# A change to a kernel

A Trainium2 kernel in raw Bass. Each change is traced through the code before it is run; then its result is given, and at the end why.

## The inputs

From the reference program:

~~~python
D_MODEL = 1024
BATCH = 1
SEQ = 128
DEPTH = 2
DEC_BATCH = 1
DEC_SEQ = 512
PAST_LEN = 128
GRID_W = 64
HEAD_DIM = 64
N_Q_HEADS = 8
N_KV_HEADS = 2
Q_PER_KV = N_Q_HEADS // N_KV_HEADS
ATTN_W = N_Q_HEADS * HEAD_DIM
KV_W = N_KV_HEADS * HEAD_DIM
WINDOW = 128
BLOCK = 128
ATTN_SCALE = 0.125
ROPE_THETA = 10000.0
NEG = -1e30
RWKV_HEADS = 4
RWKV_W = RWKV_HEADS * HEAD_DIM
DECAY_RANK = 64
ICLR_RANK = 64
GATE_RANK = 128
SHIFT_WIDTH = 3
DECAY_SCALE = 0.6065306597126334
GN_EPS = 64e-5
RWKV_IN_W = 3 * RWKV_W + GATE_RANK + 2 * DECAY_RANK + 2 * ICLR_RANK
RWKV_SPLITS = (RWKV_W, 2 * RWKV_W, 3 * RWKV_W, 3 * RWKV_W + GATE_RANK,
               3 * RWKV_W + GATE_RANK + 2 * DECAY_RANK)
FNET_GROUPS = 4
FNET_W = FNET_GROUPS * HEAD_DIM
MIX_W = ATTN_W + RWKV_W + FNET_W
IN_W = ATTN_W + 2 * KV_W + RWKV_IN_W + FNET_W
IN_SPLITS = (ATTN_W, ATTN_W + KV_W, ATTN_W + 2 * KV_W, ATTN_W + 2 * KV_W + RWKV_IN_W)
D_FF = -(-8 * D_MODEL // (3 * 256)) * 256
RMS_EPS = 1e-6
~~~

The reference program's inputs, by name, type and shape:

~~~text
x_prompt: float32 [1, 128, 1024]
x_sample: float32 [1, 512, 1024]
cache_k: float32 [1, 2, 128, 2, 64]
cache_v: float32 [1, 2, 128, 2, 64]
state_rwkv: float32 [1, 2, 2, 4, 64, 64]
c: float32 [1, 1024]
c_ctx: float32 [1024]
w_ada: float32 [2, 1024, 6144]
b_ada: float32 [2, 6144]
norm_mix_g: float32 [2, 1024]
norm_ffn_g: float32 [2, 1024]
w_in: float32 [2, 1024, 2176]
w_out: float32 [2, 1024, 1024]
attn_sink: float32 [2, 8]
rwkv_shift_w: float32 [2, 3, 1152]
rwkv_w0: float32 [2, 2, 256]
rwkv_w_up: float32 [2, 2, 64, 256]
rwkv_a0: float32 [2, 2, 256]
rwkv_a_up: float32 [2, 2, 64, 256]
rwkv_g_up: float32 [2, 128, 256]
rwkv_k_k: float32 [2, 256]
rwkv_k_a: float32 [2, 256]
rwkv_r_k: float32 [2, 4, 64]
rwkv_ln_g: float32 [2, 256]
rwkv_ln_b: float32 [2, 256]
ffn_w_in: float32 [2, 1024, 5632]
ffn_w_out: float32 [2, 2816, 1024]
norm_final_g: float32 [1024]
~~~

## The kernel

This version passes the check below. Parts that the changes do not touch are left out, as marked.

~~~python
import math
import numpy as np
import concourse.bass as bass
from concourse import mybir
from contextlib import ExitStack
D = 1024
NC_ = 128
NL = 512
T = NL + NC_
DEPTH = 2
KT = D // 128
DFF = 2816
# ... lines 13 to 176 left out
    def __init__(self, sem, per_layer, primed=0):
        self.sem, self.per, self.made, self.primed = sem, per_layer, 0, primed
# ... lines 179 to 181 left out
    def upto(self, l, n):
        assert l * self.per + n + self.primed > 0
        return l * self.per + n + self.primed
# ... lines 185 to 190 left out
        self.eng, self.sem, self.n = eng, sem, 0
# ... lines 192 to 195 left out
def build(nc, I, O):
# ... lines 197 to 201 left out
    MUL, ADD, SUB, MAX = ALU.mult, ALU.add, ALU.subtract, ALU.max
    ctx = ExitStack()
    with ctx:
# ... lines 205 to 211 left out
        def sem(name):
            return ctx.enter_context(nc.semaphore(name))
# ... lines 214 to 218 left out
        with ExitStack() as states:
            MN, *St = [states.enter_context(nc.sbuf_tensor(n_, s_, f32)) for n_, s_ in (
# ... lines 221 to 234 left out
        cvec = sb("cvec", [128, 16])
# ... lines 236 to 252 left out
        with ExitStack() as small:
            kcT, ckv, kvout, s0in, BN1 = [small.enter_context(nc.sbuf_tensor(n_, s_, f32)) for n_, s_ in (
# ... lines 255 to 337 left out
        sq = ush[:, 4:6, :]
# ... lines 339 to 351 left out
        ps = [PS[:, i, :] for i in range(8)]
# ... lines 353 to 380 left out
        sq_ready = sig("sq_ready", 2 * KT)
        sq_used = sig("sq_used", 2 * (KT - 1))
# ... lines 383 to 405 left out
        s_ps, s_sb = sig("s_ps", NATT), sig("s_sb", 2 * NATT)
        nsink_ready = sig("nsink_ready", 1)
        p_exp = sig("p_exp", 2 * NATT)
        den_diag = sig("den_diag", NATT)
        pt_ps, pt_sb = sig("pt_ps", 2 * NATT), sig("pt_sb", 2 * NATT)
        pv_done = sig("pv_done", NATT)
        o_sb = sig("o_sb", NATT)
        mn_zero = sem("mn_zero")
        ctx_zero = sig("ctx_zero", 1)
        n2 = NPAIR
        s0_ps = sig("s0_ps", 4, primed=1)
        s0_sb = sig("s0_sb", 4)
        tok_ps, tok_sb = sig("tok_ps", n2), sig("tok_sb", n2)
        prod_ps, lp_sb, diag_sb, t0_sb = (sig(x_, n2) for x_ in ("prod_ps", "lp_sb", "diag_sb", "t0_sb"))
        xy_ps, xy_sb = sig("xy_ps", 6 * n2), sig("xy_sb", 6 * n2)
        p1_ps, p1_sb = sig("p1_ps", 5 * n2), sig("p1_sb", 5 * n2)
        ug_ps, ug_sb = sig("ug_ps", n2), sig("ug_sb", n2)
        qmn_ps, qmn_sb = sig("qmn_ps", n2), sig("qmn_sb", n2)
        nstep = sum(1 for g in GROUPS for s in chain_steps(g) if needs_state(s[5], s[2]))
        st_ps, st_sb = sig("st_ps", nstep), sig("st_sb", nstep)
        y_ps, y_sb = sig("y_ps", n2), sig("y_sb", n2)
        fin_ps, fin_sb, fin_st = sig("fin_ps", 1), sig("fin_sb", 1), sig("fin_st", 128)
        ysq_ready = sig("ysq_ready", 2)
        nsum_ready = sig("nsum_ready", 2)
        root_done = sig("root_done", 2)
        rms_inv = sig("rms_inv", 2)
        var_inv = sig("var_inv", 2)
        ft_done = sig("ft_done", 2)
        hid_sig = sig("hid_sig", NPLAIN)
        h_full = sig("h_full", KT)
        t_sum, t_high, t_split = sig("t_sum", 4), sig("t_high", 4), sig("t_split", 4)
        s_sum = sig("s_sum", 4 * NFAST)
        bh_ready, bl_ready = sig("bh_ready", 7 * NFAST), sig("bl_ready", 7 * NFAST)
        sp_done = sig("sp_done", 7 * NFAST)
        ps_copied = sig("ps_copied", 3 * NFAST)
        ps_taken = sig("ps_taken", 4 * NFAST)
# ... lines 442 to 448 stand in the diff
        def acc_item(name):
            i = ITEM_AT[name]
            return i, ps[i % 2], ps[2 + i % 2]
        def post_item(name):
            i = POST_AT[name]
            return i, ps[4 + 2 * (i % 2)], ps[5 + 2 * (i % 2)]
        def post_taken(e, l, name):
            i = POST_AT[name]
            e.wait_ge(post_free[i % 2].sem, post_free[i % 2].upto(l, i // 2 + 1))
        def taken(e, l, name):
            i = ITEM_AT[name]
            e.wait_ge(acc_free[i % 2].sem, acc_free[i % 2].upto(l, i // 2 + 1))
        def layer_before(e, l):
            for f in acc_free:
                e.wait_ge(f.sem, f.upto(l, 0))
        def unit_weights(l, u):
            _, ck, g, nk = UNITS[u]
            raw_w = chunk_at((l,) + ck)[:, 0:2 * nk * 128].rearrange("p (k c) -> p k c", k=nk)
            if u < 2:
                flat = h_lo[:, 4 * u:4 * u + 4, :].rearrange("p k t -> p (k t)")
                parts = [flat[:, nk * 128 * i:nk * 128 * (i + 1)].rearrange("p (k c) -> p k c", k=nk) for i in range(2)]
            elif u == NPROJ:
                parts = [rows_[:, 0:2, :].rearrange("p a t -> p (a t)")[:, 0:nk * 128].rearrange("p (k c) -> p k c", k=nk)
                         for rows_ in (row_lo[:, 13:15, :], in_lo[:, 4:6, :])]
            else:
                if u < NPROJ:
                    flat = (win0, win1)[u % 2].rearrange("p i c -> p (i c)")
                elif u == FFN0 + 2:
                    flat = wsplit
                elif u < FFN0 + 2 * NPLAIN:
                    flat = UNIT_AT[u % 2]
                else:
                    flat = F2_AT[(u - FFN0 - 2 * NPLAIN) % KT % 3]
                parts = [flat[:, nk * 128 * i:nk * 128 * (i + 1)].rearrange("p (k c) -> p k c", k=nk) for i in range(2)]
            return (l,) + ck, raw_w[:, :, 128 * g:128 * g + 128], parts[0], parts[1]
        def fast_slot(si, q):
# ... lines 485 to 501 left out
        def fast_in(q):
            first, second, left, right = slice(0, 4), slice(4, 8), slice(0, TH), slice(TH, T)
# ... lines 504 to 509 left out
        def params(e, l):
            e.wait_ge(par_ready.sem, par_ready.upto(l, 0))
            def prm(at, n, src):
                e.dma_start(prow[at:at + n, :], src.rearrange("(a p) -> a p", p=128)).then_inc(ld_prow[l], 16)
            prm(PR_ADA, 48, I["b_ada"][l])
            prm(PR_NMIX, 8, I["norm_mix_g"][l])
            prm(PR_NFFN, 8, I["norm_ffn_g"][l])
            for j in range(3):
                prm(PR_SHIFT + 9 * j, 9, I["rwkv_shift_w"][l, j])
            for d in range(2):
                prm(PR_W0 + 2 * d, 2, I["rwkv_w0"][l, d])
                prm(PR_A0 + 2 * d, 2, I["rwkv_a0"][l, d])
            prm(PR_KK, 2, I["rwkv_k_k"][l])
            prm(PR_KA, 2, I["rwkv_k_a"][l])
            prm(PR_RK, 2, I["rwkv_r_k"][l].rearrange("h d -> (h d)"))
            prm(PR_LNG, 2, I["rwkv_ln_g"][l])
            prm(PR_LNB, 2, I["rwkv_ln_b"][l])
        block = ctx.enter_context(nc.Block())
        @block.sync
        def _(e):
# ... lines 530 to 556 left out
            for n, (l, kind, i) in enumerate(CHUNKS):
# ... lines 558 to 564 left out
                if (kind, i) == ("f1", 0) and l + 1 < DEPTH:
                    params(e, l + 1)
# ... lines 567 to 577 left out
                def src(w, c0, n_):
                    return w[l, :, c0:c0 + n_].rearrange("(k p) c -> p k c", p=128)
# ... lines 580 to 583 left out
                    w_ = 256 if i < 4 else 128
                    e.dma_start(dst[:, :, 0:w_], src(I["w_in"], 768 + 256 * i, w_)).then_inc(done, 16)
                elif kind == "q":
                    for j in range(2):
                        for g in range(2):
                            e.dma_start(dst[:, :, 128 * j + 64 * g:128 * j + 64 * g + 64],
                                        src(I["w_in"], 128 * i + 64 * j + 256 * g, 64)).then_inc(done, 16)
                elif kind in ("k", "v", "fn"):
                    c0 = {"k": 512, "v": 640, "fn": 1920 + 128 * i}[kind]
                    e.dma_start(dst[:, :, 0:128], src(I["w_in"], c0, 128)).then_inc(done, 16)
                elif kind == "wo":
                    wo = I["w_out"]
                    c0 = 256 * i
                    for g in range(2):
                        e.dma_start(dst[64 * g:64 * g + 64, 0:4, :],
                                    wo[l, 256 * g:256 * g + 256, c0:c0 + 256].rearrange(
                                        "(k p) c -> p k c", p=64)).then_inc(done, 16)
                    e.dma_start(dst[:, 4:8, :], wo[l, 512:1024, c0:c0 + 256].rearrange(
                        "(k p) c -> p k c", p=128)).then_inc(done, 16)
                elif kind == "f1":
                    for g in range(2):
                        e.dma_start(dst[:, :, 128 * g:128 * g + 128],
                                    src(I["ffn_w_in"], DFF * g + 128 * i, 128)).then_inc(done, 16)
                else:
                    a, b = PARTS[i // 4]
                    c0 = 256 * (i % 4)
                    e.dma_start(ring[:, sl, 0:(b - a) * 256].rearrange("p (k c) -> p k c", k=b - a),
                                I["ffn_w_out"][l, 128 * a:128 * b, c0:c0 + 256].rearrange(
                                    "(k p) c -> p k c", p=128)).then_inc(done, 16)
            e.wait_ge(sp_done.sem, sp_done.upto(DEPTH - 1, 7 * NFAST))
            e.dma_start(grow, I["norm_final_g"].partition_broadcast(128)).then_inc(ld_grow, 16)
            for t in range(5):
                e.wait_ge(y_act if t % 2 else y_dve, t // 2 + 1)
                dst = O["y_s"][0, 128 * t:128 * t + 128, :] if t < 4 else O["y_p"][0]
                e.dma_start(dst, xo[:, t, :]).then_inc(y_stored, 16)
            e.wait_ge(y_stored, 80)
# ... lines 620 to 631 stand in the diff
                def weight_low(u):
                    _, raw_w, hi, lo = unit_weights(l, u)
                    e.wait_ge(wh_ready.sem, wh_ready.upto(l, u + 1))
                    nc.gpsimd.tensor_tensor(lo, raw_w, hi, SUB).then_inc(wl_ready(), 1)
                weight_low(0)
                weight_low(1)
                if l == 0:
                    e.dma_start(masks[:, :, :], I["t_masks"]).then_inc(ld_tab, 16)
                    e.dma_start(lvl[:, :, :, :], I["t_lvl"]).then_inc(ld_tab, 16)
                    e.dma_start(attmask[:, :], I["t_attmask"]).then_inc(ld_tab, 16)
                    e.dma_start(reset[:, :], I["t_reset"]).then_inc(ld_tab, 16)
                layer_before(e, l)
                nc.gpsimd.memset(raw[:, :, 0:1], 0.0)
                nc.gpsimd.memset(raw[:, :, 513:514], 0.0)
                nc.gpsimd.memset(raw[:, :, 642:643], 0.0).then_inc(pads_zero(), 1)
                for u in range(2, UNIT_OF[("q", 2)]):
                    weight_low(u)
                e.wait_ge(ld_rope.sem, ld_rope.upto(l, 16))
                for r in range(5):
                    weight_low(UNIT_OF[("q", 2)] + r)
                    dst = qt[:, r, 0:NL] if r < 4 else kt[:, 0:NL]
                    e.wait_ge(rot_raw.sem, rot_raw.upto(l, r + 1))
                    nc.gpsimd.tensor_tensor(dst, raw[:, r % 2, 0:NL], rope[:, 0, :], MUL).then_inc(rot_cos(), 1)
                weight_low(NPROJ - 1)
                taken(e, l, ("kvT", 0))
                e.dma_start(O["new_k"][0, l].rearrange("s h d -> s (h d)"), kvout[:, :]).then_inc(kv_stored(16), 16)
                e.dma_start(O["new_v"][0, l].rearrange("s h d -> s (h d)"), vtok[:, 512:640]).then_inc(kv_stored(16), 16)
                e.wait_ge(conv_out.sem, conv_out.upto(l, 9))
                e.wait_ge(acc_ready.sem, acc_ready.upto(l, ITEM_AT[("w", 0, 0)] + 1))
                for t in range(2):
                    nc.gpsimd.tensor_scalar(rate[t], ush[:, 2 + t, :], par[:, PR_KK + t:PR_KK + t + 1], None,
                                            MUL).then_inc(kk_raw(), 1)
                for t in range(2):
                    own.after(nc.gpsimd.tensor_tensor(bon[t], ush[:, t, :], ush[:, 2 + t, :], MUL))
                    nc.gpsimd.tensor_scalar(bon[t], bon[t], par[:, PR_RK + t:PR_RK + t + 1], None,
                                            MUL).then_inc(rk_prod(), 1)
# ... lines 668 to 687 left out
                state_in(0)
                by_r_and_rate(0)
                unit_diagonals(0)
                state_in(1)
                for g in range(1, 4):
                    unit_diagonals(g)
                e.wait_ge(fin_sb.sem, fin_sb.upto(l, 1))
                for t in range(2):
                    for d in range(2):
                        for g in range(2):
                            e.dma_start(O["new_s"][0, l, d, 2 * t + g],
                                        stout[:, t, d, 64 * g:64 * g + 64]).then_inc(fin_st(16), 16)
                unit_diagonals(4)
                def add_squares(la, which, k):
                    e.wait_ge(sq_ready.sem, sq_ready.upto(la, which * KT + k + 1))
                    nc.gpsimd.tensor_tensor(sq[:, 1, :], sq[:, 1, :], sq[:, 0, :], ADD).then_inc(sq_pair(), 1)
                for u in range(NPROJ, FFN0):
                    weight_low(u)
                    k = u - NPROJ - 2
                    if k in PAIR_ENDS:
                        add_squares(l, 1, k)
                e.wait_ge(fin_st.sem, fin_st.upto(l, 128))
                e.wait_ge(kv_stored.sem, kv_stored.upto(l, 32))
                for u in range(FFN0, NUNIT):
                    weight_low(u)
                    k = u - (NUNIT - KT) - 2
                    if k in PAIR_ENDS:
                        add_squares(l + 1, 0, k)
        @block.tensor
        def _(e):
            mm = nc.tensor.matmul
            tr = nc.tensor.transpose
            e.wait_ge(ld_const, 16 * 3)
            tr(ps[6][:, 0:16], crow, ident[0:16, 0:16]).then_inc(xT_ps, 1)
            for t in range(5):
                e.wait_ge(ld_x[t], 16)
# ... lines 724 to 730 stand in the diff
                    last.then_inc(xT_ps, 1)
            e.wait_ge(c_ready, 3)
            def quarters(out, w, k, n, v):
                for c in range(4):
                    last = mm(out[32 * c:32 * c + 32, 0:QW], w, v[:, QW * c:QW * c + QW], start=(k == 0), stop=(k == n - 1))
                return last
            def spread(lat, cx, v):
                for at, n, c in ((0, QW, 0), (QW, QW, 1), (2 * QW, QW, 2), (3 * QW, NL - 3 * QW, 3), (NL, NC_, 3)):
                    w = mats[:, 5 + c, :]
                    out = cx[:, at - NL:at - NL + n] if at >= NL else lat[:, at:at + n]
                    last = mm(out, w, v[:, at - QW * c:at - QW * c + n], start=True, stop=True)
                return last
            for l in range(DEPTH):
                def begin(name):
                    i, lat, cx = acc_item(name)
                    e.wait_ge(acc_free[i % 2].sem, acc_free[i % 2].upto(l, i // 2))
                    return lat, cx
                def chunk(name, of=None):
                    key = (l if of is None else of,) + name
                    landed(e, key)
                    return chunk_at(key)
                def both(lat, cx, w, k, n, v):
# ... lines 753 to 759 stand in the diff
                def pair_part(which, k):
                    if k < KT - 2 and k not in PAIR_ENDS:
                        return
                    la = l if which else l + 1
                    if k in PAIR_ENDS:
                        e.wait_ge(sq_pair.sem, sq_pair.upto(l, (0 if which else 3) + k // 2 + 1))
                        quarters(ps[5], onesD[:, 0:32], k - 1, KT, sq[:, 1, :]).then_inc(sq_used(2), 2)
                    else:
                        norm_part(la, which, k)
                def last_part(k):
                    if k in PAIR_ENDS:
                        e.wait_ge(sq_pair.sem, sq_pair.upto(l, 3 + k // 2 + 1))
                    else:
                        e.wait_ge(sq_ready.sem, sq_ready.upto(DEPTH, k + 1))
                    if k in PAIR_ENDS or k >= KT - 2:
                        for at, c0, step in ((0, 0, 128), (128, NL, 0)):
                            for c in range(4):
                                last = mm(ps[5][32 * c:32 * c + 32, at:at + 128], onesD[:, 0:32],
                                          sq[:, k % 2, c0 + step * c:c0 + step * c + 128],
                                          start=(k == 1 and at == 0), stop=(k == KT - 1), skip_group_check=True)
                        last.then_inc((sq_used if k < KT - 1 else nsum_ready).sem, 2 if k in PAIR_ENDS else 1)
                    if k >= 1:
                        e.wait_ge(xo_sb, k)
                    for t in range(5):
                        out = ps[4 + 2 * (k % 2)][:, 128 * t:128 * t + 128] if t < 4 else ps[7][:, 0:128]
                        last = tr(out, x[:, k, 128 * t:128 * t + 128], ident)
                    last.then_inc(xo_ps, 1)
                def warm(n):
                    for _ in range(n):
                        mm(ps[6][:, 0:256], ident, mats[:, 0:2, :], start=True, stop=True)
                def inverse(which):
                    lat, cx = begin(("inv", which))
                    if l == 0 and which == 0:
                        lat, cx = FIRST_INV
                    e.wait_ge(rms_inv.sem, rms_inv.upto(l, which + 1))
                    spread(lat, cx, rot[:, 0:QW]).then_inc(acc_ready(), 1)
                def ada_rows(j, la):
                    if j >= 2:
                        e.wait_ge(mrow_sb.sem, mrow_sb.upto(la, j - 1))
                    bank = ps[6 + j % 2]
                    w = [chunk(("ada", 2 * j + i), la)[:, 0:2048].rearrange("p (k c) -> p k c", k=KT) for i in range(2)]
# ... lines 801 to 806 left out
                def ada_cols(j, la):
                    e.wait_ge(mrow_sb.sem, mrow_sb.upto(la, j + 1))
                    bank, at = (ps[4], 8 * ADA_BLOCK[j]) if j < 4 else (ps[5], 8 * j)
                    last = mm(bank[:, at:at + 8], mrow[:, :],
                              ident.rearrange("p (g s) -> p g s", g=4)[:, :, 0:2], start=True, stop=True)
                    last.then_inc(mcol_ps(), 1)
# ... lines 813 to 840 left out
                        last.then_inc(acc_ready(), 1)
                def first_two(u):
                    on_high = [(k, p) for k in range(KT) for p in (0, 1)]
                    on_low = [(k, 2) for k in range(KT)]
                    unit(u, on_high, 3 * KT)
                    unit(u + 1, on_high, 3 * KT)
                    unit(u, on_low, 3 * KT, len(on_high))
                    unit(u + 1, on_low, 3 * KT, len(on_high))
                def whole(u):
                    nk = UNITS[u][3]
                    unit(u, [(k, p) for k in range(nk) for p in range(3)], 3 * nk)
                def product(si, q):
                    n, w_hi, w_lo = fast_slot(si, q)
                    v_hi, v_lo, _ = fast_in(q)
                    bank = ps[5] if q in (A12, S1_, S4_) else ps[6 + si % 2]
                    e.wait_ge(bl_ready.sem, bl_ready.upto(l, 7 * si + q + 1))
                    if si == 0 and q in T_AT:
                        e.wait_ge(t_split.sem, t_split.upto(l, T_AT[q] + 1))
                    if q == A11 and si >= 2:
                        e.wait_ge(ps_taken.sem, ps_taken.upto(l, 4 * (si - 1)))
                    if q == A12 and si >= 1:
                        e.wait_ge(ps_taken.sem, ps_taken.upto(l, 4 * (si - 1) + 3))
                    if q in (S2_, S3_, S4_):
                        e.wait_ge(ps_copied.sem, ps_copied.upto(l, 3 * si + {S2_: 1, S3_: 2, S4_: 3}[q]))
                    if q in (S1_, A22):
                        e.wait_ge(ps_taken.sem, ps_taken.upto(l, 4 * si + {S1_: 1, A22: 2}[q]))
                    for k in range(4):
                        for p in range(3):
                            last = mm(bank[:, 0:TH], (w_lo if p == 1 else w_hi)[:, k, :],
                                      (v_lo if p == 2 else v_hi)[:, k, :],
                                      start=(q in (A11, A12, S1_) and k == 0 and p == 0),
                                      stop=(k == 3 and p == 2), skip_group_check=True)
                    last.then_inc(sp_done(), 1)
                def small():
                    e.wait_ge(ld_prow[l], 16 * 15)
                    lat, cx = begin(("small", 0))
# ... lines 877 to 883 stand in the diff
                            ada_cols(0, l)
                        if k == 3:
                            small()
                    ada_rows(1, l)
                    inverse(0)
                    ada_cols(1, l)
                    warm(8)
                else:
                    small()
                def swap(r):
                    if r >= 2:
                        e.wait_ge(swap_read.sem, swap_read.upto(l, r - 1))
                    e.wait_ge(rot_raw.sem, rot_raw.upto(l, r + 1))
                    mm(ps[6 + r % 2][:, :], swapm, raw[:, r % 2, 0:NL], start=True, stop=True).then_inc(swap_ps(), 1)
                if l > 0:
                    warm(4)
                if l > 0:
                    inverse(0)
                warm(4)
                if l > 0:
                    first_two(0)
                else:
                    for k0 in (0, KT // 2):
                        on_high = [(k, p) for k in range(k0, k0 + KT // 2) for p in (0, 1)]
                        on_low = [(k, 2) for k in range(k0, k0 + KT // 2)]
                        unit(0, on_high, 3 * KT, 3 * k0)
                        unit(1, on_high, 3 * KT, 3 * k0)
                        if k0 == 0:
                            ada_rows(2, l)
                            ada_rows(3, l)
                            e.wait_ge(h_scaled.sem, h_scaled.upto(l, KT // 2))
                            ada_cols(2, l)
                        unit(0, on_low, 3 * KT, 3 * k0 + KT)
                        if k0 == 0:
                            ada_cols(3, l)
                        unit(1, on_low, 3 * KT, 3 * k0 + KT)
                ada_rows(4, l)
                for m in range(2, 9):
                    whole(UNIT_OF[("rw", m)])
                    if m % 2 == 0:
                        ada_cols(3 + m // 2, l)
                    if m % 2 == 1:
# ... lines 926 to 998 left out
                ada_cols(8, l)
# ... lines 1000 to 1005 left out
                ada_cols(9, l)
# ... lines 1007 to 1009 left out
                ada_cols(10, l)
                ada_rows(11, l)
                lora_rows("a", 1)
                ada_cols(11, l)
                def attention(first, last_pair, items_before):
                    for q_ in range(2):
                        e.wait_ge(acc_free[q_].sem, acc_free[q_].upto(l, (items_before + 1 - q_) // 2))
                    def scores(m):
# ... lines 1018 to 1021 left out
                        for kind, t, nt in key_runs(b):
                            w = 128 * nt
                            for g in range(2):
                                r = slice(64 * g, 64 * g + 64)
# ... lines 1026 to 1071 left out
                rows_of = (slice(0, 64), slice(64, 128))
# ... lines 1073 to 1076 left out
                def recurrence(first, last_group, items_before, pairs_before):
                    for q_ in range(2):
                        e.wait_ge(acc_free[q_].sem, acc_free[q_].upto(l, (items_before + 1 - q_) // 2))
                    e.wait_ge(o_sb.sem, o_sb.upto(l, pairs_before))
                    halves = [(hd, ck, rows_of[ck], rows_of[1 - ck]) for hd in range(2) for ck in range(2)]
                    def products(g, n):
# ... lines 1083 to 1085 left out
                        tiles = [(hd, rows_of[hd], rows_of[ck], rows_of[1 - ck],
                                  slice(128 * t + 64 * ck, 128 * t + 64 * ck + 64)) for ck in range(2) for hd in range(2)]
# ... lines 1088 to 1095 left out
                    def token_tiles(g, n):
# ... lines 1097 to 1102 left out
                        c = slice(128 * t, 128 * t + 128)
# ... lines 1104 to 1118 left out
                    for g in range(first, last_group):
# ... lines 1120 to 1173 left out
                        for n, (p, ht, d, t) in enumerate(group):
                            e.wait_ge(ug_sb.sem, ug_sb.upto(l, base + n + 1))
                            quads = [(rows_of[hd], hd, ps[2 * p + ck], rows_of[ck], slice(64 * hd, 64 * hd + 64))
# ... lines 1177 to 1260 left out
                for m in range(2, KT):
                    unit(NPROJ + m, early + late, 3 * KT)
                    pair_part(1, m - 2)
                    if ahead and m == 3:
                        ada_cols(0, ahead)
                        ada_rows(1, ahead)
                    if ahead and m == 5:
                        ada_cols(1, ahead)
                        ada_rows(2, ahead)
                pair_part(1, KT - 2)
                if ahead:
                    ada_cols(2, ahead)
                    ada_rows(3, ahead)
                else:
                    warm(4)
                pair_part(1, KT - 1)
                warm(3)
                inverse(1)
                warm(4)
                first_two(FFN0)
                if ahead:
                    ada_cols(3, ahead)
                for u in range(FFN0 + 2, FFN0 + 2 * NPLAIN):
                    whole(u)
                for part in range(len(PARTS)):
                    for si in fast_pairs(part):
                        for q in range(7):
                            product(si, q)
                    for m in range(KT):
                        whole(UNIT_OF[("f2", m, part)])
                        if part == len(PARTS) - 1 and m > 0:
                            if ahead:
                                pair_part(0, m - 1)
                            else:
                                last_part(m - 1)
                if ahead:
                    warm(4)
                    pair_part(0, KT - 1)
                else:
                    last_part(KT - 1)
            e.wait_ge(root_done.sem, root_done.upto(DEPTH, 1))
            mm(ps[5][:, 256:260], rot[:, 0:128], mats[:, 5:9, 0], start=True, stop=True)
            mm(ps[5][:, 260:261], rot[:, 128:256], mats[:, 5, 0:1], start=True, stop=True).then_inc(rcol_ps, 1)
# ... lines 1304 to 1320 stand in the diff
                act(sq[:, k % 2, :], x[:, k, :], ACT.Square).then_inc(sq_ready() if l < DEPTH else sq_ready.sem, 1)
            def load_root_table():
                act(root_table[:, :], eps[:, 0:1], ACT.Sqrt)
            def norm_root(l, which):
                e.wait_ge(nsum_ready.sem, nsum_ready.upto(l, which + 1))
                act(rot[:, 0:QW], ps[5][:, 0:QW], ACT.Sqrt, bias=eps[:, 0:1]).then_inc(
                    root_done(), 1)
            def norm_shift(l, which):
                dst = h_hi if which else in_hi
                for k in range(KT):
                    e.wait_ge(h_scaled.sem, h_scaled.upto(l, which * KT + k + 1))
                    for s, (a, b) in enumerate(STREAMS):
# ... lines 1333 to 1339 stand in the diff
                    e.wait_ge(acc_ready.sem, acc_ready.upto(l, i + 1))
# ... lines 1341 to 1348 stand in the diff
                    act(par[:, :], lat[:, 0:NPR], ACT.Copy).then_inc(free(), 1)
                    taken(e, l, ("small", 0))
                    act(omka[:, :], par[:, PR_KA:PR_KA + 2], ACT.Copy, scale=-1.0, bias=1.0).then_inc(par_ready(), 1)
                def weight_high(u, of=None):
                    name = UNITS[u][0]
                    if name[0] == "f2":
                        _, m, part = name
                        if m == 0:
                            e.wait_ge(bl_ready.sem, bl_ready.upto(l, 7 * fast_pairs(part)[-1] + S4_ + 1))
                        elif m < 3:
                            e.wait_ge(sp_done.sem, sp_done.upto(l, 7 * (fast_pairs(part)[-1] + 1)))
                        else:
                            e.wait_ge(acc_ready.sem, acc_ready.upto(l, ITEM_AT[("f2", m - 3, part)] + 1))
                    elif u >= 2 and u != FFN0 + 2:
                        e.wait_ge(acc_ready.sem, acc_ready.upto(l, ITEM_AT[UNITS[u - 2][0]] + 1))
                    key, raw_w, hi, lo = unit_weights(l if of is None else of, u)
                    landed(e, key)
                    act(hi, raw_w, ACT.Copy).then_inc(wh_ready(), 1)
                if l == 0:
                    weight_high(0)
                    weight_high(1)
                norm_shift(l, 0)
                e.wait_ge(pads_zero.sem, pads_zero.upto(l, 1))
                def ada_rows(j, la):
                    e.wait_ge(ada_done.sem, ada_done.upto(la, 2 * j + 2))
                    e.wait_ge(mcol_ps.sem, mcol_ps.upto(la, j))
                    act(mrow[:, :], ps[6 + j % 2][:, 0:128], ACT.Copy).then_inc(mrow_sb(), 1)
                for m in range(9):
                    weight_high(m + 2)
                    free, lat, cx = ready(("rw", m))
                    if m >= 2:
                        e.wait_ge(conv_out.sem, conv_out.upto(l, m - 1))
                    act(raw[:, m % 2, 1:TH + 1], lat[:, 0:TH], ACT.Copy)
                    act(raw[:, m % 2, TH + 1:NL + 1], cx[:, 0:NL - TH], ACT.Copy)
                    act(raw[:, m % 2, NL + 2:T + 2], cx[:, NL - TH:TH], ACT.Copy)
                    w1 = par[:, PR_SHIFT + 9 + m:PR_SHIFT + 10 + m]
# ... lines 1385 to 1459 left out
                for t in range(2):
                    e.wait_ge(kk_raw.sem, kk_raw.upto(l, t + 1))
                    act(rate_sq[t], rate[t], ACT.Square).then_inc(kk_sq(), 1)
# ... lines 1463 to 1566 left out
                for t in range(2):
                    post_taken(e, l, ("mean", t))
                    act(e01[:, t, :], ush[:, 2 + t, :], ACT.Square).then_inc(ysq_ready(), 1)
# ... lines 1570 to 1579 left out
                for k in range(KT):
# ... lines 1581 to 1585 left out
                    norm_square(l, 1, k)
# ... lines 1587 to 1658 left out
                for part in range(len(PARTS)):
# ... lines 1660 to 1674 left out
                        e.wait_ge(hid_split.sem, hid_split.upto(l, NPLAIN + si))
                        product_copy(si, S2_, E2, own_x)
                        block_ahead(si, S2_, 5)
                        product_copy(si, S1_, G5[:, :], ps[5])
                        block_ahead(si, S1_, 5)
                        if ends:
                            weight_high(f2)
                        block_ahead(si, S3_, 5)
                        block_ahead(si, S4_, 5)
                        left_or_right_silu(si, 3, E2)
                        block_ahead(si, A22, 5)
                    pair_high(si, tile)
                    weight_high(f2 + 1)
                    if final:
                        load_root_table()
                    for m in range(KT):
                        if m + 2 < KT:
                            weight_high(f2 + m + 2)
                        elif final and ahead:
                            weight_high(m + 2 - KT, ahead)
                        if final:
                            taken(e, l, ("f2", m, part))
                            norm_square(l + 1, 0, m)
                    if not final:
                        for n in range(5):
                            block_high(FAST[part + 1], n)
            e.wait_ge(nsum_ready.sem, nsum_ready.upto(DEPTH, 1))
            act(rot[:, 0:256], ps[5][:, 0:256], ACT.Sqrt, bias=eps[:, 0:1]).then_inc(root_done.sem, 1)
            e.wait_ge(rcol_sb, 1)
            e.wait_ge(xo_sb, KT)
            for t in (1, 3):
                act(xo[:, t, :], xo[:, t, :], ACT.Copy, scale=rcol[:, t:t + 1]).then_inc(y_act, 1)
        @block.vector
        def _(e):
            own = Own(e, dve_own)
            V = nc.vector
# ... lines 1711 to 1721 stand in the diff
                g = par[:, (PR_NMIX, PR_NFFN)[which]:(PR_NMIX, PR_NFFN)[which] + 8][:, k].unsqueeze(2).to_broadcast(
                    [128, k.stop - k.start, 2])
                V.scalar_tensor_tensor(gain[:, which, k, :], mod[:, n + k.start:n + k.stop, :], 1.0, g,
                                       ADD, MUL).then_inc(gain_ready(), 1)
                e.wait_ge(gain_ready.sem, gain_ready.upto(l, 3 if which else part + 1))
            def mod_half(l, part):
                e.wait_ge(mcol_ps.sem, mcol_ps.upto(l, 2 * part + 2))
                for at in (4 * part, 8 + 4 * part):
                    own.after(V.tensor_tensor(mod[:, at:at + 4, :],
                                              ps[4][:, 2 * at:2 * at + 8].rearrange("p (m s) -> p m s", s=2),
                                              par[:, PR_ADA + at:PR_ADA + at + 4].unsqueeze(2).to_broadcast([128, 4, 2]),
                                              ADD))
                gains(l, 0, part)
            def norm_inverse(l, which):
                e.wait_ge(root_done.sem, root_done.upto(l, which + 1))
                V.reciprocal(rot[:, 0:QW], rot[:, 0:QW]).then_inc(rms_inv(), 1)
            def norm_scale(l, which, tiles, low=True):
                i, lat, cx = acc_item(("inv", which))
                e.wait_ge(acc_ready.sem, acc_ready.upto(l, i + 1))
                first = l == 0 and which == 0
                if first:
                    lat, cx = FIRST_INV
                for k in tiles:
                    for s, (a, b) in enumerate(STREAMS):
                        last = V.scalar_tensor_tensor(h[:, k, a:b], x[:, k, a:b], gain[:, which, k, s:s + 1],
                                                      (lat[:, :], cx[:, 0:NC_])[s], MUL, MUL)
                    last.then_inc(h_scaled(), 1)
                if tiles[-1] == KT - 1:
                    e.wait_ge(h_scaled.sem, h_scaled.upto(l, which * KT + KT))
                    if not first:
                        e.sem_inc(acc_free[i % 2](), 1)
                if low:
                    for k in tiles:
                        low_part(l, which, k)
            def low_part(l, which, k):
                hi, lo = (h_hi, h_lo) if which else (in_hi, in_lo)
                e.wait_ge(h_ready.sem, h_ready.upto(l, which * KT + k + 1))
                for s, (a, b) in enumerate(STREAMS):
# ... lines 1760 to 1766 stand in the diff
                    e.wait_ge(acc_ready.sem, acc_ready.upto(l, i + 1))
                    return acc_free[i % 2], lat, cx
                layer_before(e, l)
                def row_copy(j):
                    e.wait_ge(ada_done.sem, ada_done.upto(l, 2 * j + 2))
                    if j >= 1:
                        e.wait_ge(mcol_ps.sem, mcol_ps.upto(l, j))
                    V.tensor_copy(mrow[:, :], ps[6 + j % 2][:, 0:128]).then_inc(mrow_sb(), 1)
                if l == 0:
                    row_copy(0)
                    free, lat, cx = ready(("small", 0))
                    V.tensor_copy(par[:, :], lat[:, 0:NPR]).then_inc(free(), 1)
                    taken(e, l, ("small", 0))
                    V.tensor_scalar(omka[:, :], par[:, PR_KA:PR_KA + 2], -1.0, 1.0, MUL, ADD).then_inc(par_ready(), 1)
                    norm_inverse(l, 0)
                    row_copy(1)
                    e.wait_ge(par_ready.sem, par_ready.upto(l, 1))
                    mod_half(l, 0)
                    e.wait_ge(acc_ready.sem, acc_ready.upto(l, ITEM_AT[("inv", 0)] + 1))
                    e.sem_inc(acc_free[ITEM_AT[("inv", 0)] % 2](), 1)
                    norm_scale(l, 0, range(KT // 2))
                    row_copy(2)
                    row_copy(3)
                    mod_half(l, 1)
                    norm_scale(l, 0, range(KT // 2, KT))
                else:
                    norm_inverse(l, 0)
                    e.wait_ge(par_ready.sem, par_ready.upto(l, 1))
                    mod_half(l, 0)
                    mod_half(l, 1)
                    norm_scale(l, 0, range(KT))
                for m in range(9):
                    taken(e, l, ("rw", m))
                    wl = par[:, PR_SHIFT + m:PR_SHIFT + m + 1]
                    wr = par[:, PR_SHIFT + 18 + m:PR_SHIFT + 19 + m]
                    r_ = raw[:, m % 2, :]
# ... lines 1803 to 1958 left out
                def recurrence(first, last_group):
                    for g in range(first, last_group):
# ... lines 1961 to 2007 left out
                        for n, (p, ht, d, t) in enumerate(group):
                            e.wait_ge(qmn_ps.sem, qmn_ps.upto(l, base + n + 1))
                            c = slice(128 * t, 128 * t + 128)
# ... lines 2011 to 2021 left out
                        for i, (p, ht, d, t, hf, ck) in enumerate(steps):
# ... lines 2023 to 2035 left out
                            c = slice(128 * t, 128 * t + 128)
# ... lines 2037 to 2082 left out
                def turned(k):
                    e.wait_ge(ld_grow, 16)
                    e.wait_ge(xo_ps, k + 1)
                    c = slice(128 * k, 128 * k + 128)
# ... lines 2087 to 2101 left out
                def plain_gate(i):
                    free, lat, cx = ready(("gate", i))
                    e.wait_ge(hid_sig.sem, hid_sig.upto(l, i + 1))
                    e.sem_inc(free(), 1)
# ... lines 2106 to 2227 left out
def tables():
# ... lines 2229 to 2264 left out
    for g in range(2):
        o = slice(HD * g, HD * g + HD)
# ... lines 2267 to 2302 left out
~~~

## The check

Each version is built for the chip and then run in the instruction-level simulator with its race detector on. The run must end, and the outputs must be finite and agree with the reference within bounds. A version can fail by a data race, a semaphore race, a deadlock, NaN or inf, wrong values, a read of memory that it has not written, or a refusal by the build. The simulator fills memory that was never written with NaN and refuses most reads of bytes that still belong to an earlier tile. The race detector takes semaphore waits and drains, with what follows from them, as order. Queue order serves between TensorE's matmuls and transposes, except in the row-tile case below; on another engine it does not order a compute instruction's write after an earlier compute instruction's read, whatever the distance. It also counts as data races, when nothing orders them, two engines on one PSUM bank and 32-partition quadrant, reads included; two matmuls from different row tiles of one tiling mode into one bank and quadrant; and two Pool instructions in which different Q7 cores both read or both write the same 16 partitions, the cores being counted from each operand's start partition. A wait on an engine's compute instruction covers its earlier compute instructions. Most reads of SBUF or PSUM bytes last written under another tensor's name are refused, padding included.

## Change 1, to the kernel above

~~~diff
--- before.py
+++ after.py
@@ -442,7 +442,8 @@
         g_sig = sig("g_sig", 2 * NFAST)
         right_ready = sig("right_ready", NFAST)
         hid_high = sig("hid_high", NFAST)
-        xT_ps, xT_sb, c_ready = sem("xT_ps"), sem("xT_sb"), sem("c_ready")
+        xT_ps, c_ready = sem("xT_ps"), sem("c_ready")
+        xT_sb, sq_first = [[sem(f"{n_}{q_}") for q_ in range(2)] for n_ in ("xT_sb", "sq_first")]
         ld_grow, xo_ps, xo_sb, rcol_ps, rcol_sb = (sem(x_) for x_ in ("ld_grow", "xo_ps", "xo_sb", "rcol_ps", "rcol_sb"))
         y_dve, y_act, y_stored = sem("y_dve"), sem("y_act"), sem("y_stored")
         dve_own, pool_own = sem("dve_own"), sem("pool_own")
@@ -620,12 +621,12 @@
         @block.gpsimd
         def _(e):
             own = Own(e, pool_own)
-            params(e, 0)
             nc.gpsimd.memset(eps[:, 0:1], RMS_EPS).then_inc(mn_zero, 1)
             nc.gpsimd.memset(eps[:, 1:2], 1e-12).then_inc(mn_zero, 1)
             nc.gpsimd.memset(eps[:, 2:3], GN_EPS).then_inc(mn_zero, 1)
             nc.gpsimd.memset(ones[:, :], 1.0).then_inc(mn_zero, 1)
             nc.gpsimd.memset(csil[:, :, :], 0.0).then_inc(mn_zero, 1)
+            params(e, 0)
             e.wait_ge(mn_zero, 5)
             e.wait_ge(xT_ps, 11)
             for l in range(DEPTH):
@@ -724,7 +725,7 @@
                 for g in range(2):
                     n = 2 * t + g
                     if n >= 2:
-                        e.wait_ge(xT_sb, n - 1)
+                        e.wait_ge(xT_sb[g], t)
                     for k in range(4):
                         last = tr(ps[4 + n % 2][:, 128 * k:128 * k + 128],
                                   xin[:, t, 512 * g + 128 * k:512 * g + 128 * k + 128], ident)
@@ -753,7 +754,10 @@
                     mm(lat[:, :], w, v[:, 0:NL], start=(k == 0), stop=(k == n - 1))
                     return mm(cx[:, 0:NC_], w, v[:, NL:T], start=(k == 0), stop=(k == n - 1))
                 def norm_part(la, which, k):
-                    e.wait_ge(sq_ready.sem, sq_ready.upto(la, which * KT + k + 1))
+                    if la == 0 and which == 0:
+                        e.wait_ge(sq_first[k % 2], k // 2 + 1)
+                    else:
+                        e.wait_ge(sq_ready.sem, sq_ready.upto(la, which * KT + k + 1))
                     done = sq_used if k < KT - 1 else nsum_ready
                     quarters(ps[5], onesD[:, 0:32], k, KT, sq[:, k % 2, :]).then_inc(
                         done(), 1)
@@ -877,7 +881,8 @@
                     tr(lat[:, 0:NPR], prow[:, :], ident[0:NPR, 0:NPR]).then_inc(acc_ready(), 1)
                 if l == 0:
                     ada_rows(0, l)
-                    e.wait_ge(xT_sb, 10)
+                    e.wait_ge(xT_sb[0], 5)
+                    e.wait_ge(xT_sb[1], 5)
                     for k in range(KT):
                         norm_part(0, 0, k)
                         if k == 1:
@@ -1304,17 +1309,13 @@
         @block.scalar
         def _(e):
             act = nc.scalar.activation
-            e.wait_ge(mn_zero, 5)
-            e.wait_ge(xT_ps, 1)
-            act(cvec[:, :], ps[6][:, 0:16], ACT.Copy).then_inc(c_ready, 1)
             e.wait_ge(c_ready, 1)
             act(csil_s[:, :], cvec[:, 0:16], ACT.Sigmoid).then_inc(c_ready, 1)
-            for n in range(10):
-                t, g = n // 2, n % 2
-                e.wait_ge(xT_ps, n + 2)
-                c = slice(128 * t, 128 * t + 128)
-                act(x[:, 4 * g:4 * g + 4, c], ps[4 + n % 2][:, :].rearrange("p (k t) -> p k t", k=4),
-                    ACT.Copy).then_inc(xT_sb, 1)
+            for t in range(5):
+                e.wait_ge(xT_ps, 2 * t + 2)
+                act(x[:, 0:4, 128 * t:128 * t + 128], ps[4][:, :].rearrange("p (k t) -> p k t", k=4),
+                    ACT.Copy).then_inc(xT_sb[0], 1)
+            e.wait_ge(mn_zero, 5)
             def norm_square(l, which, k):
                 if k >= 2:
                     e.wait_ge(sq_used.sem, sq_used.upto(l, which * (KT - 1) + k - 1))
@@ -1333,7 +1334,8 @@
                         last = act(dst[:, k, a:b], h[:, k, a:b], ACT.Identity,
                                    bias=mod[:, 24 * which + k, s:s + 1])
                     last.then_inc(h_ready(), 1)
-            e.wait_ge(xT_sb, 10)
+            for q_ in range(2):
+                e.wait_ge(xT_sb[q_], 5)
             for l in range(DEPTH):
                 def ready(name):
                     i, lat, cx = acc_item(name)
@@ -1341,8 +1343,10 @@
                     return acc_free[i % 2], lat, cx
                 layer_before(e, l)
                 if l == 0:
-                    for k in range(KT):
-                        norm_square(0, 0, k)
+                    for k in range(0, KT, 2):
+                        if k >= 2:
+                            e.wait_ge(sq_used.sem, sq_used.upto(0, k - 1))
+                        act(sq[:, 0, :], x[:, k, :], ACT.Square).then_inc(sq_first[0], 1)
                 norm_root(l, 0)
                 if l > 0:
                     free, lat, cx = ready(("small", 0))
@@ -1711,11 +1715,17 @@
             for s in signals.values():
                 if s.primed:
                     e.sem_inc(s.sem, s.primed)
+            e.wait_ge(xT_ps, 1)
+            V.tensor_copy(cvec[:, :], ps[6][:, 0:16]).then_inc(c_ready, 1)
+            e.wait_ge(mn_zero, 5)
             e.wait_ge(c_ready, 2)
-            e.wait_ge(mn_zero, 5)
             V.tensor_tensor(csil[:, :, 0:2].rearrange("p k s -> p s k"), cvec[:, 0:16].rearrange("p (s k) -> p s k", s=2),
                             csil_s.rearrange("p (s k) -> p s k", s=2), MUL).then_inc(c_ready, 1)
             V.tensor_tensor(eye64[:, :], ident[:, 0:64], ident[:, 64:128], ADD)
+            for t in range(5):
+                e.wait_ge(xT_ps, 2 * t + 3)
+                V.tensor_copy(x[:, 4:8, 128 * t:128 * t + 128],
+                              ps[5][:, :].rearrange("p (k t) -> p k t", k=4)).then_inc(xT_sb[1], 1)
             def gains(l, which, part=0):
                 k = slice(0, KT) if which else slice(4 * part, 4 * part + 4)
                 n = 24 * which + 8
@@ -1760,7 +1770,13 @@
                     last = V.scalar_tensor_tensor(lo[:, k, a:b], h[:, k, a:b], mod[:, 24 * which + k, s:s + 1],
                                                   hi[:, k, a:b], ADD, SUB)
                 last.then_inc(hl_ready(), 1)
-            e.wait_ge(xT_sb, 10)
+            for q_ in range(2):
+                e.wait_ge(xT_sb[q_], 5)
+            for k in range(1, KT, 2):
+                if k >= 2:
+                    e.wait_ge(sq_used.sem, sq_used.upto(0, k - 1))
+                V.tensor_tensor(sq[:, 1, :], x[:, k, :], x[:, k, :], MUL).then_inc(sq_first[1], 1)
+            e.sem_inc(sq_ready(KT), KT)
             for l in range(DEPTH):
                 def ready(name):
                     i, lat, cx = acc_item(name)
~~~

### Trace

1. The hunks in order.
   - Semaphores: `xT_sb` becomes two semaphores, and `sq_first` is a new pair.
   - Pool: `params(e, 0)` moves behind the five memsets (`eps`, `ones`, `csil`, `prow`).
   - TensorE: `ps[4 + n % 2]` reuse waits on `xT_sb[g]` at `t`.
   - TensorE: `norm_part` for layer 0, which 0, waits on `sq_first[k % 2]`.
   - TensorE: the `xT_sb` 10 wait becomes two waits of 5.
   - ScalarE: the `cvec` copy leaves, only the `ps[4]` half of `x` is copied, and the `mn_zero` wait comes later.
   - ScalarE: both `xT_sb` halves are waited for.
   - ScalarE: only the even squares, into `sq[:, 0, :]`.
   - VectorE: gains the `cvec` copy from `ps[6]` and the `ps[5]` half of `x`.
   - VectorE: gains the odd squares into `sq[:, 1, :]` and a `sem_inc` of 8 on `sq_ready`, all ahead of its layer loop.

2. `cvec` and `c_ready`. TensorE writes `ps[6][:, 0:16]` and raises `xT_ps` to 1. VectorE waits for 1, copies, and c_ready becomes 1. ScalarE waits for 1, runs Sigmoid into `csil_s`, and c_ready becomes 2. VectorE waits for `mn_zero` 5 and `c_ready` 2, writes `csil`, and c_ready becomes 3. TensorE waits for 3 before it writes `ps[6]` in `ada_rows(0, l)`. The VectorE read of its own `cvec` stands behind c_ready 2, whose chain contains the copy's own increment. `ident` for `eye64` is covered through TensorE's `e.wait_ge(ld_const, 16 * 3)` and `xT_ps`. This chain closes.

3. Pool move. `params` waits `par_ready.upto(l, 0)`, which is the primed value. VectorE gives it in `e.sem_inc(s.sem, s.primed)` before any wait that the diff prints. The memsets ahead of it wait for nothing. The later start of `prow` loading is met by `e.wait_ge(ld_prow[l], 16 * 15)`. No cycle arises here.

4. Transpose evacuation. Group n=2t+g raises `xT_ps` to n+2. ScalarE waits 2t+2 (2, 4, 6, 8, 10) and reads `ps[4]`. VectorE waits 2t+3 (3, 5, 7, 9, 11) and reads `ps[5]`. TensorE at n=2 (t=1, g=0) waits `xT_sb[0]` 1, which is the copy of n=0. At n=3 it waits `xT_sb[1]` 1, and at n=9 `xT_sb[1]` 4, the copy of n=7. Each bank is written only after its one reader has finished. The PSUM page of the Trainium skill asks for ordering by bank and quadrant, and these waits give it. The two readers use different banks, and VectorE and ScalarE may both read PSUM.

5. Could a square read an `x` half that has not landed? k=4 on ScalarE reads the VectorE half, and k=1 on VectorE reads the ScalarE half. Both engines wait 5 on both `xT_sb` semaphores first. The VectorE read-after-write on its own half also stands behind its own semaphore, as the Vector engine page of the Trainium skill requires.

6. The `sq` slots. ScalarE at k=2 waits sq_used 1, at k=4 waits 3 and at k=6 waits 5. VectorE at k=3 waits 2, at k=5 waits 4 and at k=7 waits 6. The count k-1 means parts 0 to k-2 are done, so the slot's previous reader is finished. TensorE waits `sq_first[k % 2]` at k//2+1: 1, 1, 2, 2, 3, 3, 4, 4. The numbers match. `V.tensor_tensor` takes `x[:, k, :]` twice, one start quadrant in SBUF, which is legal.

7. `sq_ready`. Its first eight increments of layer 0 now come as one VectorE `sem_inc` of 8. Later waits for which=1 ask for 8+k+1, so they still need ScalarE's k+1 increments from `norm_square(l, 1, k)`. No printed wait in layer 0 asks for 1 to 8 any more. The sequencer may post the 8 before the last square has completed, but the readers of those squares use `sq_first`. No early pass results.

8. Does the VectorE square loop fit with what TensorE does between norm parts? TensorE in layer 0 runs `ada_rows(0, l)`, then `for k in range(KT): norm_part(0, 0, k)`, with `ada_cols(0, l)` under `if k == 1:` and `small()` under `if k == 3:`.
   - k=0: waits sq_first[0] 1, sq_used becomes 1.
   - k=1: waits sq_first[1] 1, sq_used becomes 2.
   - Still k=1: `ada_cols(0, l)` begins with `e.wait_ge(mrow_sb.sem, mrow_sb.upto(la, j + 1))`, that is one `mrow_sb` increment beyond the primed value.

9. Who raises `mrow_sb` first? On VectorE `row_copy(0)` does, through `V.tensor_copy(mrow[:, :], ...).then_inc(mrow_sb(), 1)`. It stands inside `for l in range(DEPTH)`, after the new loop. The ScalarE `ada_rows` also raises it, but its definition comes after `norm_root(l, 0)`, which waits `nsum_ready`. TensorE posts `nsum_ready` only at norm part k=7. ScalarE therefore cannot supply the first increment either.

10. VectorE by hand in the new loop.
   - k=1: no wait, sq_first[1] becomes 1.
   - k=3: waits sq_used 2, met after TensorE's part 1, sq_first[1] becomes 2.
   - k=5: waits sq_used 4, which needs norm parts 2 and 3.
   TensorE is held at `ada_cols(0, l)` after part 1, so sq_used stays at 2. VectorE never reaches `row_copy(0)`, so `mrow_sb` never rises.

11. Can another engine break this? ScalarE does k=0, then k=2 after sq_used 1, then waits at k=4 for sq_used 3 and stops too. Pool raises neither semaphore in its printed lines and has other work. The old code kept all eight squares on ScalarE, so VectorE was free to run `row_copy(0)` while the parts went on. `sq_used` could be satisfied early only if it were primed, but `upto` adds the primed value to every wait. The same holds for `mrow_sb`. The cycle stands: TensorE waits for VectorE's `row_copy(0)`, VectorE's k=5 square waits for TensorE's parts 2 and 3.

12. Remaining places. The `mn_zero` wait on ScalarE still precedes the first use of `eps[:, 0:1]` in `norm_root`. Sigmoid reads `cvec` only among the printed operands. `sq[:, 1, :]` is next written by ScalarE in layer 0, behind `nsum_ready` and so behind VectorE's last square. None of these yields an earlier fault.

13. Weighing. The copies, banks and slot counts close with their waits. The cycle of step 10 is independent of timing, because each queue is in program order and both waits lack any other source. It is met at the start of layer 0, before any output is stored, and no race was found ahead of it. The forecast is a hang of TensorE, VectorE and ScalarE.

Verdict before the run: it deadlocks (chance of passing: 3 in 100).

### Result

The version deadlocked.

~~~text
DeadlockException: Deadlock detected!
simulate(): machine quiescent with 56 timeline(s) still parked — deadlock:
  core 0 I-1081: parked on SemWait { wait: SyncWait { sync_type: semaphore, id: 141, ant_name: Some("mrow_sb"), wait_mode: sem_ge_imm, wait_value: Some(1), wait_reg: None }, receive_overhead_ns: 29 }
  core 0 I-18203: parked on SemWait { wait: SyncWait { sync_type: semaphore, id: 135, ant_name: Some("sq_used"), wait_mode: sem_ge_imm, wait_value: Some(3), wait_reg: None }, receive_overhead_ns: 8 }
[cut]
~~~

## Trying a fix

Steps 8 to 11 found it: `mrow_sb` 1 is TensorE's wait in `ada_cols(0, l)`, `sq_used` 3 ScalarE's at k=4; VectorE's wait for 4 is presumably in the cut part. The repair must put `row_copy(0)` ahead of the odd squares that wait on `sq_used`.

~~~diff
--- before.py
+++ after.py
@@ -1773,9 +1773,4 @@
             for q_ in range(2):
                 e.wait_ge(xT_sb[q_], 5)
-            for k in range(1, KT, 2):
-                if k >= 2:
-                    e.wait_ge(sq_used.sem, sq_used.upto(0, k - 1))
-                V.tensor_tensor(sq[:, 1, :], x[:, k, :], x[:, k, :], MUL).then_inc(sq_first[1], 1)
-            e.sem_inc(sq_ready(KT), KT)
             for l in range(DEPTH):
                 def ready(name):
@@ -1791,4 +1786,9 @@
                 if l == 0:
                     row_copy(0)
+                    for k in range(1, KT, 2):
+                        if k >= 2:
+                            e.wait_ge(sq_used.sem, sq_used.upto(0, k - 1))
+                        V.tensor_tensor(sq[:, 1, :], x[:, k, :], x[:, k, :], MUL).then_inc(sq_first[1], 1)
+                    e.sem_inc(sq_ready(KT), KT)
                     free, lat, cx = ready(("small", 0))
                     V.tensor_copy(par[:, :], lat[:, 0:NPR]).then_inc(free(), 1)
~~~

`row_copy(0)` needs only `ada_rows(0, l)`, which TensorE runs before part 0. Then `ada_cols(0, l)` passes, parts 2 and 3 raise `sq_used` to 4, and the remaining squares alternate with their parts. `small()` needs no result of the squares beyond the primed `acc_free`. All counts stay, and `sq_ready` still gets its 8 before VectorE's `h_scaled`. The remaining risk is a race in left-out lines that the hang hid. Chance of passing: 86 in 100.

The patched version passed the check.

The run confirms that the cycle is gone and that no further fault showed; it does not test each moved line alone, and the patched version was not run on a chip. That `ada_rows(0, l)` raises `ada_done` for `row_copy(0)`, and that `acc_free` is primed, stand in left-out lines, so the try took both on trust. It is a cure: the split work stays, but the k=1 square no longer overlaps `ada_rows(0, l)`. The cause's "must put `row_copy(0)` ahead" is too strong: k=3 needs `sq_used` 2, so a place before k=5 would do.

## Why change 1 failed

The deciding rule comes from the code: each queue meets its waits in program order, and no other queue can reach an increment of either awaited semaphore: the ScalarE source of `mrow_sb` stands behind `nsum_ready`, which needs part 7. Before the change ScalarE made all eight squares, so VectorE could reach `row_copy(0)` meanwhile.

A chip would be expected to hang too (not run); the Trainium skill's page on debugging hangs names unsatisfiable semaphore waits as a cause.

The trace in hindsight. Steps 8 to 11 decided it, and the message bears them out; VectorE's wait is not shown. Step 1 is false in "the five memsets (`eps`, `ones`, `csil`, `prow`)": the five are three on `eps`, one on `ones` and one on `csil`, and `prow` is loaded by DMA in `params`. Nothing rested on it. Step 3 leaned on the unprinted definition of `par_ready`. Step 12 followed `sq[:, 1, :]` only under that name: `sq` is `ush[:, 4:6, :]`, and writes to those bytes as `ush` may stand in left-out lines. The patched version keeps the split copies, the new semaphores and the moved `params`, so steps 2 to 7 met no contradiction in the simulator, though no hunk was run alone.

To carry over. When work in a lockstep exchange moves onto another engine, list what that engine's queue does later and check whether the partner, partway through the exchange, waits for any of it, directly or through a third engine.
